# A change to a kernel

A Trainium2 kernel in Tile. Each change is traced through the code before it is run; then its result is given, and at the end why.

## The inputs

From the reference program:

~~~python
D_MODEL = 1024
BATCH = 1
SEQ = 512
DEPTH = 2
CTX_LEN = 256
GRID_W = 64
HEAD_DIM = 64
ROPE_THETA = 10000.0
QBLK = 128
EPS = 1e-6
A_HEADS = (D_MODEL // 2) // HEAD_DIM
A_KV_HEADS = A_HEADS // 4
A_WIDTH = A_HEADS * HEAD_DIM
B_WIDTH = D_MODEL - A_WIDTH
CONV_WIDTH = 31
AB_IN = A_WIDTH + 2 * A_KV_HEADS * HEAD_DIM + 2 * B_WIDTH
C_HEADS = (D_MODEL // 2) // HEAD_DIM
C_KV_HEADS = C_HEADS // 4
C_WIDTH = C_HEADS * HEAD_DIM
WINDOW = 128
D_WIDTH = D_MODEL - C_WIDTH
POOL_SIZES = (2, 4, 8, 16)
POOL_GROUP_WIDTH = D_WIDTH // len(POOL_SIZES)
CD_IN = C_WIDTH + 2 * C_KV_HEADS * HEAD_DIM + D_WIDTH
N_EXPERT_GROUPS = 4
EXPERTS_PER_GROUP = 8
N_EXPERTS = N_EXPERT_GROUPS * EXPERTS_PER_GROUP
TOP_K_INNER = 2
D_EXPERT = D_MODEL // 2
MOE_BLOCK = 128
kernel_name = 'hybrid_dit_gqa_conformer_swa_pool_hmoe'
~~~

The reference program's inputs, by name, type and shape:

~~~text
x: float32 [1, 512, 1024]
c: float32 [1, 1024]
ctx: float32 [1, 256, 1024]
c_ctx: float32 [1024]
mod_w: float32 [2, 1024, 6144]
mod_b: float32 [2, 6144]
ln1_g: float32 [2, 1024]
ln2_g: float32 [2, 1024]
w_in_ab: float32 [1, 1024, 1792]
w_out_ab: float32 [1, 1024, 1024]
q_norm_a: float32 [1, 64]
k_norm_a: float32 [1, 64]
conv_w: float32 [1, 31, 512]
conv_b: float32 [1, 512]
conv_ln_g: float32 [1, 512]
conv_ln_b: float32 [1, 512]
w_in_cd: float32 [1, 1024, 1280]
w_out_cd: float32 [1, 1024, 1024]
q_norm_c: float32 [1, 64]
k_norm_c: float32 [1, 64]
sink_c: float32 [1, 8]
pool_w: float32 [1, 4, 128, 128]
pool_scale: float32 [1, 512]
rt_grp_w: float32 [2, 1024, 4]
rt_grp_b: float32 [2, 4]
rt_exp_w: float32 [2, 1024, 32]
rt_exp_b: float32 [2, 32]
ex_gate: float32 [2, 32, 1024, 512]
ex_up: float32 [2, 32, 1024, 512]
ex_down: float32 [2, 32, 512, 1024]
~~~

## The kernel

This version passes the check below. Parts that the changes do not touch are left out, as marked.

~~~python
from contextlib import ExitStack
import concourse.bass as bass
import concourse.tile as tile
from concourse import mybir
from concourse._compat import with_exitstack
F32 = mybir.dt.float32
F32R = mybir.dt.float32r
BF = mybir.dt.bfloat16
I32 = mybir.dt.int32
AF = mybir.ActivationFunctionType
OP = mybir.AluOpType
AX = mybir.AxisListType
# ... lines 13 to 16 left out
D = 1024
KT = D // 128
NX, NC = 512, 256
XT, CT = NX // 128, NC // 128
NTK = NX + NC
TT = XT + CT
EPS = 1e-6
NE, NG, EPG, FE = 32, 4, 8, 512
# ... lines 25 to 38 left out
def const_layout():
    cols, off = {}, 0
    for name, n in (("id", 128), ("s2", 2), ("iota", 256),
# ... lines 42 to 48 left out
def hybrid_dit_kernel(ctx: ExitStack, tc: tile.TileContext, a, out, dbg=None):
# ... lines 50 to 54 left out
    keep = ctx.enter_context(tc.tile_pool(name="keep", bufs=1))
# ... lines 56 to 89 left out
    def X(t):
        return Xs[t]
    def x_tiles(*ts):
        if 0 in ts:
            xa = keep.tile([128, XT, D], F32, tag="X0", name="X0", bufs=1)
            Xs.update((t, xa[:, t, :]) for t in range(XT))
        for t in range(XT, TT):
            if t in ts:
                Xs[t] = keep.tile([128, D], F32, tag=f"X{t}", name=f"X{t}", bufs=1)
# ... lines 99 to 124 left out
    def tok(t):
        return slice(t * 128, (t + 1) * 128)
    def gemv(l, ch, w):
# ... lines 128 to 134 left out
        rows = keep.tile([128, 512], F32, tag="mrows", name="mrows", bufs=1)
        nc.vector.tensor_copy(rows, ps)
        def finish():
            pt = sm("mpt")
            for b in range(4):
                nc.tensor.matmul(pt[:, 2 * b:2 * b + 2], rows[:, b * 128:(b + 1) * 128], C("s2"), start=True, stop=True)
# ... lines 141 to 149 left out
    rowD = [{n: dram.tile([2, D], F32, name=f"row{n}{l}") for n in ("g1", "A2", "B2", "g2")} for l in range(2)]
# ... lines 151 to 166 left out
    def row_bcast(l, name, r, dst):
        nc.sync.dma_start(dst, rowD[l][name][r:r + 1, :].to_broadcast([128, D]))
# ... lines 169 to 178 left out
    def rstd_of(work, src, junk):
        return rpow(work, square_sum(work, src, junk), 1, 1.0 / D)
    class Split:
# ... lines 182 to 187 left out
        def high(self, t):
            hi = pages.new("wh", F32R)
            nc.scalar.activation(hi, t, AF.Copy)
            self.parts[0].append(hi)
        def low(self, t, eng=nc.vector):
            lo = pages.new("wl", F32R)
            eng.tensor_tensor(lo, t, self.parts[0][len(self.parts[1])].bitcast(F32), OP.subtract)
            self.parts[1].append(lo)
# ... lines 196 to 220 left out
    def qk_norm(l, t, ps, withq, v, work, room=None, fill=lambda n: None):
# ... lines 222 to 234 left out
        nc.scalar.activation(v[:, t, :], ps[:, 640:768], AF.Copy)
        ss = work.tile([128, 10], F32, tag="qss", name="qss", bufs=2)
        nc.vector.tensor_reduce(ss[:, :nh], t1[:, :nh, :], AX.X, OP.add)
# ... lines 238 to 241 left out
    def qk_rotate(l, t, n0, qn, W, mid):
# ... lines 243 to 262 left out
        if withq:
            nc.scalar.activation(qs[:, :, 0, :].bitcast(F32R), qn[:, 0:8, :], AF.Copy)
        nc.scalar.activation(ks[:, :, 0:2, :].bitcast(F32R), kn, AF.Copy)
        if withq:
            nc.vector.tensor_tensor(qs[:, :, 1, :].bitcast(F32R), qn[:, 0:8, :], qs[:, :, 0, :], OP.subtract)
        nc.vector.tensor_tensor(ks[:, :, 2:4, :].bitcast(F32R), kn, ks[:, :, 0:2, :], OP.subtract)
        return qs, ks
    def qk_trans(t, parts, QS, KS):
        qs, ks = parts
        pq = []
        if qs is not None:
            for g in range(2):
# ... lines 275 to 277 left out
                nc.scalar.activation(QS(t)[:, 4 * g:4 * g + 4, :], ps.rearrange("p (j n) -> p j n", j=4), AF.Copy)
# ... lines 279 to 282 left out
    class Attention:
        def __init__(self, l, work, units, QS, KS, v, oT, extra, between=lambda i: None):
# ... lines 285 to 287 left out
            for i in range(n + 2):
# ... lines 289 to 317 left out
                if q:
                    nc.scalar.activation(self.out(q["j"], q["t"]), q["o"][:, 0:128], AF.Copy)
# ... lines 320 to 324 left out
        def scores(self, u):
# ... lines 326 to 334 left out
            u["span"] = slice(k0, 768)
# ... lines 336 to 349 left out
        def maxi(self, u, h):
            nm = u["nm"][:, h:h + 1]
            nc.vector.tensor_reduce(nm, u["S"][h][:, u["span"]], AX.X, OP.max, negate=True)
# ... lines 353 to 369 left out
        def trans(self, u):
# ... lines 371 to 373 left out
            for c0 in range(0, 2 * nk, 4):
                ps = sm("ptp")
                n = min(4, 2 * nk - c0)
                for c in range(c0, c0 + n):
                    nc.tensor.transpose(ps[:, (c - c0) * 128:(c - c0 + 1) * 128],
                                        u["P"][c // nk][:, c % nk * 128:(c % nk + 1) * 128], ident)
                u["tp"].append((ps, c0, n))
        def evac(self, u, g):
            if g < len(u["tp"]):
                ps, c0, n = u["tp"][g]
                dst, src = u["pT"][:, c0:c0 + n, :], ps[:, :n * 128].rearrange("p (c n) -> p c n", n=128)
                nc.scalar.activation(dst, src, AF.Copy)
# ... lines 386 to 392 left out
    hD = [dram.tile([NTK, D], F32, name=f"hD{l}") for l in range(2)]
    yD = [dram.tile([NTK * 4, 512], F32, name=f"yD{l}") for l in range(2)]
    A2s = [None, None]
    class OutProj:
        def __init__(self, l, work, tiles, wo, feat, pre_a, pre_b, after_products, router, more):
            self.l, self.work, self.wo, self.feat, self.router = l, work, wo, feat, router
            nt = len(tiles)
            self.f = {}
            self.b = {}
            for r in range(1 - l, -1, -1):
                for name in ("g1", "A2", "B2")[:3 - 2 * l]:
                    b = self.b[name, r] = pages.new(name) if r else work.tile([128, D], F32, name=f"{name}b")
# ... lines 405 to 407 left out
            for i in range(nt):
# ... lines 409 to 413 left out
                if i + 2 < nt:
# ... lines 415 to 417 left out
                if i + 1 < nt:
# ... lines 419 to 433 left out
                if i + 2 < nt:
                    pre_b(tiles[i + 2])
                self.mm(s, S[s], 5, 8)
                if i == nt - 1:
# ... lines 438 to 450 left out
        def parts(self, t):
# ... lines 452 to 455 left out
            for src in self.feat(t):
                n = src.shape[1]
                nc.scalar.activation(fh[:, o:o + n, :], src, AF.Copy)
                nc.vector.tensor_tensor(fl[:, o:o + n, :], src, fh[:, o:o + n, :].bitcast(F32), OP.subtract)
# ... lines 460 to 469 left out
        def chain_a(self, t, s):
            work, r = self.work, 0 if t < XT else 1
            tmp = s["tmp"] = work.tile([128, D], F32, tag="otmp", name="otmp", bufs=1)
            for h in range(2):
                c = slice(h * 512, (h + 1) * 512)
                nc.vector.tensor_tensor(tmp[:, c], s["ps"][:, c], self.b["g1", r][:, c], OP.mult)
                nc.vector.tensor_tensor(X(t)[:, c], X(t)[:, c], tmp[:, c], OP.add)
        def chain_b(self, t, s):
            r = 0 if t < XT else 1
            hT = s["hT"] = self.work.tile([128, KT, 128], F32, tag="h2T", name="h2T", bufs=1)
            for h in range(2):
                tp = sm("h2p")
                for i in range(4):
                    k = h * 4 + i
                    nc.tensor.transpose(tp[:, i * 128:(i + 1) * 128], X(t)[:, k * 128:(k + 1) * 128], ident)
                for i in range(4):
# ... lines 486 to 489 left out
                    else:
                        nc.scalar.activation(hT[:, k, :], src, AF.Copy, scale=g)
            s["rs"] = rstd_of(self.work, X(t), s["tmp"])
# ... lines 493 to 498 left out
        def rows_a(self, t, s, eng):
            s["x2"] = self.work.tile([128, D], F32, tag="x2", name="x2", bufs=1)
            if self.l == 0:
                eng.tensor_tensor(s["x2"], X(t), self.b["A2", 0 if t < XT else 1], OP.mult)
        def rows_b(self, t, s):
# ... lines 504 to 506 left out
            else:
                nc.scalar.activation(x2, X(t), AF.Copy, scale=s["rs"][:, 0:1])
# ... lines 509 to 518 left out
    def proj(ps, h, tk, w, o, n, ks=range(KT)):
        for k in ks:
            for c, (x, p) in enumerate(((0, 0), (0, 1), (1, 0))):
                nc.tensor.matmul(ps[:, o:o + n], h(x, k, tk), w(p, k, 0, n), start=(k == 0 and c == 0),
# ... lines 523 to 550 left out
    class Conv:
# ... lines 552 to 554 left out
        def add(self, ct):
# ... lines 556 to 561 left out
            def ptap(i):
                if i == TAPS - PTAPS:
# ... lines 564 to 566 left out
                    nc.scalar.activation(self.part[ct], glu[:, ct, i:i + CW], AF.Copy, scale=w(i))
                else:
                    t = self.work.tile([128, CW], F32, tag="prod", name="prod", bufs=2)
                    nc.scalar.activation(t, glu[:, ct, i:i + CW], AF.Copy, scale=w(i))
# ... lines 571 to 591 left out
    def mixer_ab(more, after_products):
        with pool_of("m0") as m0:
            pages.add(m0, "M", 4)
            acc = m0.tile([128, 4 * CW], F32, name="acc")
            xn = [pages.new("xn") for _ in range(3)] + [acc[:, i * D:(i + 1) * D] for i in range(3)]
# ... lines 597 to 600 left out
            def ln_a(t, work, tag, bufs):
# ... lines 602 to 610 left out
                nc.vector.tensor_scalar(yn, ps, mv[:, 0:1], rs[:, 0:1], op0=OP.subtract, op1=OP.mult)
# ... lines 612 to 618 left out
            with pool_of("m0r", "right") as mr, pool_of("m0h") as mh:
                hi = mh.tile([128, KT, NTK], F32R, name="hi")
# ... lines 621 to 623 left out
                with pool_of("m0a") as work:
                    last_q, KS = mixer_ab_in(work, xn, hi, v, glu, conv)
                with pool_of("m0b") as work:
                    def last(i):
# ... lines 628 to 631 left out
                    wo = mixer_ab_att(work, lambda t: hi[:, :, tok(t)], KS, v, oT, conv, last_q, last)
# ... lines 633 to 639 left out
        for t in range(TT):
            dump(f"X0{t}", X(t))
        return slot
    def mixer_ab_in(work, xn, hi, v, glu, conv):
        la = keep.tile([128, 5, NTK], F32R, tag="X0", name="la", bufs=1)
        lows = [la[:, k, :] for k in range(5)]
        lows += [keep.tile([128, NTK], F32R, tag=f"X{t}", name=f"l{t}", bufs=1) for t in range(XT, TT)]
        def h(x, k, tk):
            return lows[k][:, tk] if x else hi[:, k, tk]
# ... lines 649 to 675 left out
        def conv_k(k):
# ... lines 677 to 683 left out
            nc.vector.tensor_copy(hi[:, k, :], hf)
            eng = nc.gpsimd if k % 2 else nc.vector
            eng.tensor_tensor(lows[k], hf, hi[:, k, :].bitcast(F32), OP.subtract)
        def mm_u(ct, b, ps, w, ks):
            col = (2 * (ct % 2) + b) * 128
            for k in ks:
                for c, (p, x) in enumerate(((0, 0), (0, 1), (1, 0))):
                    for o, n in ((0, NX), (NX, NC)):
                        nc.tensor.matmul(ps[:, o:o + n], w(p, k, col, 128), h(x, k, slice(o, o + n)),
# ... lines 693 to 761 left out
        for i in range(TT):
# ... lines 763 to 783 left out
            if i > 1:
                qk_trans(seq[i - 2], Q[i - 2], lambda t: hi[:, :, tok(t)], la)
# ... lines 786 to 792 left out
        def last(i):
            qk_trans(seq[i], Q[i], lambda t: hi[:, :, tok(t)], la)
            pages.done(rooms[i])
        return [lambda i=i: last(i) for i in (4, 5)], la
    mods = []
    def mixer_ab_att(work, QS, KS, v, oT, conv, last_q, last):
# ... lines 799 to 805 left out
        def rows():
# ... lines 807 to 811 left out
        def extra(i):
# ... lines 813 to 820 left out
            if i % 2 == 0 and n < len(jobs):
# ... lines 822 to 824 left out
                if n == 4:
                    fin.append(rows)
                if n == 6:
                    fin.append(lambda: mod_rows(0, "g2", modT[:, 0, 40:48, :]))
                if n >= len(jobs) - 2:
                    hh = n - len(jobs) + 2
                    wo[hh] = Split(raw[hh], 512)
                    st.extend((wo[hh], t) for t in raw[hh])
# ... lines 833 to 842 left out
            if len(units) - 2 <= i <= len(units):
                last(i - len(units) + 2)
# ... lines 845 to 863 left out
    class Router:
        def __init__(self, l, nt, pool):
            self.l, self.nt = l, nt
            self.LG = pool.tile([128, nt, 36], F32, name="LG")
            self.O = pool.tile([128, 2 * nt, NE], BF, name="O")
            self.sums = pool.tile([128, NE], BF, name="sums")
            self.rank = pool.tile([128, 2 * nt], F32, name="rank")
            self.m = pool.tile([128, 2, nt], F32, name="m")
# ... lines 872 to 876 left out
        def select(self, t):
            T, LG = self.temp, self.LG[:, t, :]
            gl, el = LG[:, 0:4], LG[:, 4:36].rearrange("p (g e) -> p g e", g=NG)
            gm, sc, g2, pen, em = T(1, "gm"), T(4, "sc"), T(1, "g2"), T(4, "pen"), T(NE, "em")
            nc.vector.tensor_reduce(gm, gl, AX.X, OP.max)
            nc.vector.scalar_tensor_tensor(sc, gl, gm, C("r4"), OP.is_ge, OP.mult)
            nc.vector.tensor_reduce(g2, sc, AX.X, OP.max)
            nc.vector.tensor_scalar(pen, sc, g2, NEG, op0=OP.is_lt, op1=OP.mult)
            nc.vector.tensor_tensor(em.rearrange("p (g e) -> p g e", g=NG), el, pen[:, :, None].to_broadcast([128, NG, EPG]), OP.add)
            for k in range(2):
                m, sc2, b, o = self.m[:, k, t:t + 1], T(NE, "sc2"), T(1, "b"), self.O[:, 2 * t + k, :]
                nc.vector.tensor_reduce(m, em, AX.X, OP.max)
                nc.vector.scalar_tensor_tensor(sc2, em, m, C("r32"), OP.is_equal, OP.mult)
                nc.vector.tensor_reduce(b, sc2, AX.X, OP.max)
                nc.vector.tensor_scalar(o, sc2, b, None, op0=OP.is_equal)
# ... lines 892 to 894 left out
            O2 = self.O[:, 2 * t:2 * t + 2, :]
# ... lines 896 to 899 left out
        def ranks(self, t):
            O2 = self.O[:, 2 * t:2 * t + 2, :]
# ... lines 902 to 908 left out
            rank = self.rank[:, 2 * t:2 * t + 2]
            nc.vector.tensor_reduce(rank, rk, AX.X, OP.add)
            self.eq = self.work.tile([128, 2, 256], BF, tag="r_eq", name="eq", bufs=1)
            for k in range(2):
                nc.vector.tensor_scalar(self.eq[:, k, :], C("iota"), rank[:, k:k + 1], None, op0=OP.is_equal)
# ... lines 914 to 930 left out
        def finish(self):
            val, T = self.val, self.temp
            tk, row = (T(2 * NE, n).rearrange("p (b e) -> p b e", b=2) for n in ("tk", "row"))
            nc.vector.scalar_tensor_tensor(tk, val[:, :, 1, :], 128.0, val[:, :, 0, :], OP.mult, OP.add)
            for q in range(2):
                src = tk[q * 64:(q + 1) * 64].rearrange("p b (g q i) -> p b g q i", g=2, q=2)[:, :, :, q, :]
# ... lines 937 to 945 left out
            nc.vector.scalar_tensor_tensor(sidx, tk, 4.0, row, OP.mult, OP.add)
        def weights(self, work):
            nt, gl = self.nt, self.LG[:, :, 0:4]
            T = lambda shape, name: work.tile([128] + shape, F32, name=name)
            gm, gd, gs, d, ex = T([nt], "wgm"), T([nt, 4], "wgd"), T([nt], "wgs"), T([nt], "wd"), T([nt], "wex")
            nc.vector.tensor_reduce(gm, gl, AX.X, OP.max)
            nc.vector.tensor_tensor(gd, gl, gm[:, :, None].to_broadcast([128, nt, 4]), OP.subtract)
            nc.vector.tensor_tensor(d, self.m[:, 1, :], self.m[:, 0, :], OP.subtract)
            nc.scalar.activation(gd, gd, AF.Exp)
            nc.scalar.activation(ex, d, AF.Exp)
            nc.vector.tensor_reduce(gs, gd, AX.X, OP.add)
            nc.vector.scalar_tensor_tensor(d, ex, 1.0, gs, OP.add, OP.mult)
            nc.vector.reciprocal(wt[:, :nt, 0], d)
            nc.vector.tensor_tensor(wt[:, :nt, 1], wt[:, :nt, 0], ex, OP.mult)
        def slots(self, pool, work):
            nt, val = self.nt, self.val
            self.iota = pool.tile([128, nt * 128], F32, name="iotaf")
            it = work.tile([128, nt * 128], I32, tag="ys", name="iotai", bufs=1)
            nc.gpsimd.iota(it, pattern=[[1, nt * 128]], base=0, channel_multiplier=0)
            nc.gpsimd.tensor_copy(self.iota, it)
            self.tokp = pool.tile([128, 2, NE // 2], F32, name="tokp")
            nc.vector.tensor_copy(self.tokp, gidx)
# ... lines 968 to 970 left out
            ow = work.tile([128, 2 * nt, NE], F32, tag="hi", name="ow", bufs=1)
            nc.vector.tensor_tensor(ow, self.O, wt[:, :nt, :].rearrange("p t k -> p (t k)")[:, :, None].to_broadcast([128, 2 * nt, NE]),
                                    OP.mult)
            ps = sm("wps")
            for b in range(2):
                for i in range(2 * nt):
                    eq = work.tile([128, 128], F32, name="eqf", bufs=2, tag="eqf")
                    nc.vector.tensor_scalar(eq, C("iota")[:, b * 128:(b + 1) * 128], self.rank[:, i:i + 1], None, op0=OP.is_equal)
                    nc.tensor.matmul(ps[:, b * NE:(b + 1) * NE], eq, ow[:, i, :], start=(i == 0), stop=(i == 2 * nt - 1))
            self.ws = pool.tile([128, 2, NE], F32, name="ws")
            nc.vector.tensor_copy(self.ws, ps[:, :2 * NE].rearrange("p (b e) -> p b e", b=2))
# ... lines 982 to 987 left out
    def moe(run, tail):
        l, nt = run.l, run.nt
        with pool_of(f"moe{l}") as pool:
            pages.add(pool, "S", NS[l])
            run.pools.append(pool)
            r = run.route
# ... lines 994 to 997 left out
            with pool_of(f"moew{l}") as run.wp:
# ... lines 999 to 1001 left out
    class Experts:
        def __init__(self, l, nt, pools):
            self.l, self.nt, self.ntok, self.g2b, self.pools = l, nt, nt * 128, [], pools
# ... lines 1005 to 1009 left out
        def router(self, work):
            self.route.work = work
            return self.route
# ... lines 1013 to 1016 left out
                self.W.setdefault((n, i), []).append(t)
                queue.dma_start(t, a["ex"][self.l, order[n], i, p])
                most = most and most - 1
        def used(self, *chunks):
            for c in chunks:
                pages.done(self.W.pop(c))
            self.ahead()
        def buffers(self, pool):
            self.pool = pool
            self.gu = big("gu")[:, :].rearrange("p (b n) -> p b n", b=2)
            self.yy = big("yy")[:, :].rearrange("p (b n) -> p b n", b=2)
            self.Xg = [[pool.tile([128, D], F32, name=f"Xg{b}{i}") for i in range(n)] for b, n in ((0, 3), (1, 1))]
            for t in self.Xg[0] + self.Xg[1]:
                nc.scalar.activation(t, zeros.to_broadcast([128, D]), AF.Copy)
            for ps in (self.gu, self.yy):
                nc.scalar.activation(ps.rearrange("p b n -> p (b n)"), zeros.to_broadcast([128, D]), AF.Copy)
        def gather(self, dst, idx):
            nc.gpsimd.indirect_dma_start(out=dst[:, :], out_offset=None, in_=hD[self.l][:self.ntok, :],
                                         in_offset=bass.IndirectOffsetOnAxis(ap=idx, axis=0),
                                         bounds_check=self.ntok - 1, oob_is_err=False)
        def scatter(self, b, idx):
            ys = self.wp.tile([128, 512], F32, tag=f"ys{b}", name=f"ys{b}", bufs=(3, 1)[b])
            nc.scalar.activation(ys, self.yy[:, b, :], AF.Copy)
            return lambda: self.store(ys, idx)
        def store(self, ys, idx):
            st = nc.gpsimd.indirect_dma_start(out=yD[self.l][:4 * self.ntok, :],
                                              out_offset=bass.IndirectOffsetOnAxis(ap=idx, axis=0),
                                              in_=ys[:, :], in_offset=None, bounds_check=4 * self.ntok - 1, oob_is_err=False)
            for s in self.stores:
                tc.declare_no_dep(st.ins, s, reason="rows of other assignments")
            self.stores.append(st.ins)
        def scaled(self, dst, b, w, c):
            rows = slice(c * 64, (c + 1) * 64)
            nc.vector.scalar_tensor_tensor(dst, self.yy[rows, b, :], w[rows], self.g2b[0][rows, c * 512:(c + 1) * 512], OP.mult, OP.mult)
# ... lines 1051 to 1072 stand in the diff
                    self.add(t, c, ps)
# ... lines 1074 to 1081 stand in the diff
            nc.gpsimd.tensor_tensor(lo, ys, hi.bitcast(F32), OP.subtract)
            for t in range(self.nt):
                for c in range(2):
                    rows = slice(c * 64, (c + 1) * 64)
                    ps = sm("cmb")
                    for i, y in enumerate((hi, lo)):
                        nc.tensor.matmul(ps, oh[rows, tok(t)], y[rows], start=(i == 0), stop=(i == 1))
                    self.add(t, c, ps)
        def transposed(self, src, b, n):
            xt = self.wp.tile([128, KT, 128], F32, tag=f"xt{b}", name=f"xt{b}", bufs=n)
            for h in range(2):
                ps = sm("xtp")
                for k in range(4):
                    nc.tensor.transpose(ps[:, k * 128:(k + 1) * 128], src[:, (h * 4 + k) * 128:(h * 4 + k + 1) * 128], ident)
                if self.l == 1:
                    modulate_T(1, 0, h, ps, xt)
                    continue
                dst = xt[:, h * 4:h * 4 + 4, :]
                ps = ps.rearrange("p (k n) -> p k n", k=4)
                if h:
                    nc.vector.tensor_copy(dst, ps)
                else:
                    nc.scalar.activation(dst, ps, AF.Copy)
            return xt
        def mm_gate_up(self, b, xt, q, w):
            for k in range(KT):
                for c in range(2):
                    nc.tensor.matmul(self.gu[c * 64:(c + 1) * 64, b, :], xt[:, k, q * 64:(q + 1) * 64],
# ... lines 1110 to 1116 stand in the diff
        def hidden_T(self, hh, nb):
            ps = sm("htp")
# ... lines 1119 to 1125 stand in the diff
            for f in range(4):
                for c in range(2):
                    nc.tensor.matmul(self.yy[c * 64:(c + 1) * 64, b, :], t[:, b, f % 2, f // 2, :],
                                     w[f][:, c * 512:(c + 1) * 512], start=(f == 0), stop=(f == 3))
        def main(self):
            W, Xg = self.W, self.Xg
            xT, hT = {}, {}
            NP = NE // 2
            def pair_col(t, m):
                c = (m % 2) * 8 + m // 2
                return t[:, c:c + 1]
            def gather0(m):
                self.gather(Xg[0][m % 3], pair_col(gidx[:, 0], m))
            def gather1(m):
                c = (m % 2) * 8 + m // 2
                when(cntp[0:1, c:c + 1], [POOL], lambda: self.gather(Xg[1][0], pair_col(gidx[:, 1], m)))
            def trans(m, b):
                xT[m, b] = self.transposed(Xg[b][m % 3 if b == 0 else 0], b, 2 - b)
            def down(n):
                t = hT.pop(n)
# ... lines 1146 to 1152 stand in the diff
                        self.block(1, r.ws[:, 1, e:e + 1], r.tok[:, 1, e:e + 1])
                    when(cnti[0:1, e:e + 1], COMPUTE, second)
                    self.used((n, 2))
                    return
                when(cnti[0:1, e:e + 1], [PE], lambda: self.mm_down(1, t, W[n, 2]))
                self.used((n, 2))
                self.scatter(0, sidx[:, 0, e:e + 1])()
                st = self.scatter(1, sidx[:, 1, e:e + 1])
                when(cnti[0:1, e:e + 1], [POOL], st)
            gather0(0)
            gather1(0)
            gather0(1)
            gather0(2)
            self.ahead(queue=nc.gpsimd)
            self.route.weights(self.wp)
            over = self.overflow(self.pool, self.route.cnt)
            if self.l == 1:
                self.route.slots(self.pool, self.wp)
            trans(0, 0)
            trans(0, 1)
            gather1(1)
# ... lines 1174 to 1183 stand in the diff
                hh = self.hidden(2)
                if n % 2 and m + 1 < NP:
                    trans(m + 1, 0)
                    trans(m + 1, 1)
                    if m + 3 < NP:
                        gather0(m + 3)
                    if m + 2 < NP:
# ... lines 1191 to 1204 stand in the diff
                row_bcast(self.l, "g2", len(self.g2b), t)
                self.g2b.append(t)
        def overflow(self, rp, cnt):
            nlev = (self.ntok - 2 * BLK) // BLK
            over = rp.tile([128, NE, nlev], F32, name="over")
            nc.vector.tensor_tensor(over, cnt[:, :, None].to_broadcast([128, NE, nlev]),
                                    C("lev")[:, None, :nlev].to_broadcast([128, NE, nlev]), OP.is_gt)
            self.nblk = rp.tile([128, NE], F32, name="nblk")
            nc.vector.tensor_reduce(self.nblk, over, AX.X, OP.add)
            tot = rp.tile([128, 1], F32, name="tot")
            nc.vector.tensor_reduce(tot, self.nblk, AX.X, OP.add)
            toti = rp.tile([128, 1], I32, name="toti")
            nc.vector.tensor_copy(toti, tot)
            return toti
        def rest(self, rp, toti, O, rank, nt):
            l, ns, nblk, Xr = self.l, 2 * nt, self.nblk, self.Xg[0][0]
            W = [pages.new("w") for _ in range(12)]
            nrest = nc.values_load(toti[0:1, 0:1], min_val=0, max_val=MAXOVF,
                                   skip_runtime_bounds_check_because="24 blocks of 64 hold all the assignments")
            with tc.If(nrest > 0):
                cum = [rp.tile([128, NE], F32, name=f"cum{i}") for i in range(2)]
                nc.vector.tensor_copy(cum[0], nblk)
                cur = 0
                for step in (1, 2, 4, 8, 16):
                    nc.vector.tensor_copy(cum[1 - cur][:, :step], cum[cur][:, :step])
                    nc.vector.tensor_tensor(cum[1 - cur][:, step:], cum[cur][:, step:], cum[cur][:, :NE - step], OP.add)
                    cur = 1 - cur
                inc = cum[cur]
                exc = cum[1 - cur]
                nc.vector.tensor_tensor(exc, inc, nblk, OP.subtract)
                spare = dict(tag="ys0", bufs=3) if l == 0 else dict(tag="ys", bufs=1)
                cmp = rp.tile([128, MAXOVF, NE], BF, name="cmp", **spare)
                nc.vector.tensor_tensor(cmp, inc[:, None, :].to_broadcast([128, MAXOVF, NE]),
                                        C("blk")[:, :, None].to_broadcast([128, MAXOVF, NE]), OP.is_le)
                bexp = rp.tile([128, MAXOVF], F32, name="bexp")
                nc.vector.tensor_reduce(bexp, cmp, AX.X, OP.add)
# ... lines 1241 to 1243 left out
                ob = rp.tile([128, ns, NE], F32, name="ob", **spare)
                nc.vector.tensor_tensor(ob, O, exc[:, None, :].to_broadcast([128, ns, NE]), OP.mult)
                slot = rp.tile([128, ns], F32, name="slot")
                nc.vector.tensor_reduce(slot, ob, AX.X, OP.add)
                nc.vector.scalar_tensor_tensor(slot, slot, float(BLK), rank, OP.mult, OP.add)
                low = rp.tile([128, ns], F32, name="low")
                nc.vector.tensor_scalar(low, rank, float(2 * BLK), BIG, op0=OP.is_lt, op1=OP.mult)
                sloti = rp.tile([128, ns], I32, name="sloti")
                nc.vector.scalar_tensor_tensor(sloti, slot, -float(2 * BLK), low, OP.add, OP.add)
                rows = rp.tile([128, ns], I32, name="rows")
                nc.gpsimd.iota(rows, pattern=[[512, nt], [2, 2]], base=0, channel_multiplier=4)
                fill = rp.tile([128, MAXOVF * BLK // 128], I32, name="fill")
                nc.vector.memset(fill, int(BIG))
                nc.gpsimd.dma_start(ovf[l].rearrange("(p n) o -> p (n o)", p=128), fill)
                if l == 1:
                    nc.gpsimd.dma_start(wD.rearrange("(t p k) o -> p t (k o)", p=128, k=2), wt[:, :nt, :])
                for s in range(ns):
                    nc.gpsimd.indirect_dma_start(out=ovf[l][:, :],
                                                 out_offset=bass.IndirectOffsetOnAxis(ap=sloti[:, s:s + 1], axis=0),
                                                 in_=rows[:, s:s + 1], in_offset=None,
                                                 bounds_check=MAXOVF * BLK - 1, oob_is_err=False)
                with tc.For_i(0, nrest, 1) as i:
                    e = nc.values_load(bexpi[0:1, bass.ds(i, 1)], engines=SP_ONLY, min_val=0, max_val=NE - 1,
                                       skip_runtime_bounds_check_because="clamped above")
                    for c in range(12):
                        nc.sync.dma_start(W[c], a["ex"][l, bass.ds(e, 1), c // 4, c % 4].rearrange("o p n -> (o p) n"))
                    r = rp.tile([128, 1], I32, name="r")
                    for h in range(2):
                        nc.sync.dma_start(r[h * 64:(h + 1) * 64, :], ovf[l][bass.ds(i * BLK, BLK), :])
                    rf = rp.tile([128, 3], F32, name="rf")
                    nc.vector.tensor_copy(rf[:, 0:1], r)
                    ri = rp.tile([128, 2], I32, name="ri")
                    nc.vector.tensor_tensor(ri[:, 0:1], rf[:, 0:1], C("half"), OP.add)
                    nc.vector.tensor_scalar(ri[:, 1:2], r, 2, None, op0=OP.arith_shift_right)
                    nc.gpsimd.indirect_dma_start(out=Xr[:, :], out_offset=None, in_=hD[l][:self.ntok, :],
                                                 in_offset=bass.IndirectOffsetOnAxis(ap=ri[:, 1:2], axis=0),
# ... lines 1280 to 1286 stand in the diff
                        nc.vector.tensor_scalar(ri[:, 0:1], r, 1, None, op0=OP.arith_shift_right)
                        nc.vector.memset(rf[:, 2:3], 0.0)
                        nc.gpsimd.indirect_dma_start(out=rf[:, 2:3], out_offset=None, in_=wD[:, :],
                                                     in_offset=bass.IndirectOffsetOnAxis(ap=ri[:, 0:1], axis=0),
                                                     bounds_check=2 * self.ntok - 1, oob_is_err=False)
                        self.block(0, rf[:, 2:3], rf[:, 1:2])
                    else:
                        self.rest_store(rp, ri)
            pages.done(W)
        def rest_store(self, rp, ri):
            ys = rp.tile([128, 512], F32, tag="ys1", name="ysr", bufs=1)
            nc.scalar.activation(ys, self.yy[:, 0, :], AF.Copy)
            nc.gpsimd.indirect_dma_start(out=yD[self.l][:4 * self.ntok, :],
                                         out_offset=bass.IndirectOffsetOnAxis(ap=ri[:, 0:1], axis=0),
                                         in_=ys[:, :], in_offset=None, bounds_check=4 * self.ntok - 1,
                                         oob_is_err=False)
    def combine_load(l, t):
        y = [pages.new("y") for _ in range(2)]
        src = yD[l][t * 512:(t + 1) * 512, :].rearrange("(p k q) n -> p k (q n)", k=2, q=2)
        for k in range(2):
            nc.sync.dma_start(y[k], src[:, k, :])
        return y
    def combine(t, y, g2b, eng=nc.vector):
        nc.scalar.activation(y[0], y[0], AF.Copy, scale=wt[:, t, 0:1])
        nc.vector.scalar_tensor_tensor(y[0], y[1], wt[:, t, 1:2], y[0], OP.mult, OP.add)
        eng.tensor_tensor(y[0], y[0], g2b[0 if t < XT else 1], OP.mult)
        nc.vector.tensor_tensor(X(t), X(t), y[0], OP.add)
    PAD = 8
    def mixer_cd(g2b, more, after_products):
        with pool_of("m1") as m1:
            Qs = {}
            def QS(t):
                if t not in Qs:
                    Qs[t] = pages.new("QS1", F32R, (128, 8, 128), [keep, m1])
# ... lines 1321 to 1324 left out
            with pool_of("m1k") as mk:
                KS = mk.tile([128, 4, NTK], F32R, name="KS1")
                us = mk.tile([128, 4, NX + 2 * PAD], F32, name="us")
                with pool_of("m1a") as work:
                    pages.add(work, "E", 9)
                    last = mixer_cd_in(m1, mk, g2b, QS, KS, v, us)
                    pages.drop(work)
                with pool_of("m1b") as work:
                    wo = mixer_cd_att(work, QS, KS, v, us, oT, uT, last)
# ... lines 1334 to 1341 left out
    def mixer_cd_in(m1, mk, g2b, QS, KS, v, us):
# ... lines 1343 to 1349 left out
        def rows(t, eng=nc.vector, then=lambda: None):
            y = Y[t]
            combine(t, y, g2b, eng)
            then()
            ss = square_sum(mk, X(t), y[1])
            def normed():
                rs = rpow(mk, ss, 1, 1.0 / D)
                nc.vector.tensor_scalar(y[0], X(t), rs[:, 0:1], None, op0=OP.mult)
                if t >= XT:
                    pages.free.append((keep, f"X{t}"))
# ... lines 1360 to 1362 left out
        def trans(t):
# ... lines 1364 to 1372 left out
            hi = pages.new("hi", F32R, (128, KT, 128))
            pages.done(y[0:1])
            lo = pages.new("lo", F32R, (128, KT, 128))
            for g in range(2):
# ... lines 1377 to 1383 left out
                ks = slice(4 * g, 4 * g + 4)
                nc.vector.tensor_copy(hi[:, ks, :], hf[:, ks, :])
                nc.vector.tensor_tensor(lo[:, ks, :], hf[:, ks, :], hi[:, ks, :].bitcast(F32), OP.subtract)
            pages.done(y[1:2])
            Y[t] = hi, lo
        def u_trans(t):
# ... lines 1390 to 1392 left out
            nc.scalar.activation(us[:, :, PAD + t * 128:PAD + (t + 1) * 128], ps.rearrange("p (g n) -> p g n", g=4), AF.Copy)
# ... lines 1394 to 1396 left out
        def h(t):
            return lambda x, k, tk: Y[t][x][:, k, :]
# ... lines 1399 to 1417 left out
        rows(seq[0], then=lambda: highs(wq, slice(0, 2)))()
        highs(wq, slice(2, 4))
        lows(wq)
        trans(seq[0])
        rows(seq[1])()
        for i, t in enumerate(seq):
            P[t] = big("qps")
            qkv(t, i)
            if i == 0:
                highs(wu, slice(0, 4))
# ... lines 1428 to 1440 left out
            def fill(n):
                if i + 2 < TT:
                    nxt.append(rows(seq[i + 2], nc.vector))
# ... lines 1444 to 1450 left out
            if t < XT:
                U[t] = mk.tile([128, 512], F32, tag="ut", name="ut", bufs=2)
                nc.scalar.activation(U[t], pu, AF.Copy)
# ... lines 1454 to 1458 left out
        def last():
            qk_trans(seq[-1], Q[seq[-1]], QS, KS)
            u_trans(seq[-1])
        return rotate, last
    def pool_sum(work, g, us, w):
# ... lines 1464 to 1473 left out
        def centre():
            q = work.tile([128, NX], F32, tag="q", name="q", bufs=2)
            nc.vector.scalar_tensor_tensor(q[:, 16:NX - 16], r[:, 16:NX - 16], 1.0 / w, u[:, 16:NX - 16], OP.mult, OP.subtract)
            for o, i0 in ((0, 0), (NX - 16, 16)):
                nc.vector.tensor_tensor(q[:, o:o + 16], r[:, o:o + 16], ic[:, i0:i0 + 16], OP.mult)
                nc.vector.tensor_tensor(q[:, o:o + 16], q[:, o:o + 16], u[:, o:o + 16], OP.subtract)
            return q
        return centre
    def mixer_cd_att(work, QS, KS, v, us, oT, uT, last):
# ... lines 1483 to 1489 left out
        def rows():
# ... lines 1491 to 1493 left out
        def extra(i):
# ... lines 1495 to 1497 left out
            if i == 1:
                last[0]()
            if i == 2:
                last[1]()
# ... lines 1502 to 1505 left out
            if 0 <= n < len(jobs):
# ... lines 1507 to 1511 left out
                if n == 6:
                    fin.append(rows)
                if n == 7:
                    fin.append(lambda: mod_rows(1, "g2", modT[:, 1, 40:48, :]))
                if n >= len(jobs) - 2:
                    hh = n - len(jobs) + 2
                    wo[hh] = Split(raw[hh], 512)
                    st.extend((wo[hh], t) for t in raw[hh])
# ... lines 1520 to 1523 left out
        def pool(g):
            mean = pool_sum(work, g, us, POOLS[g])
            def mix(q):
# ... lines 1527 to 1530 left out
                nc.scalar.activation(uT[g // 2][:, g % 2, :], py, AF.Copy, scale=plsc[:, g:g + 1])
# ... lines 1532 to 1541 left out
        units = [(j, t) for t in range(XT) for j in range(4)]
        Attention(1, work, units, QS, KS, v, oT, extra, between)
        for f in low:
            f()
        for w, t in st:
            w.step(t)
        return wo
    right = [ExitStack(), ExitStack()]
    def extra_slot(l):
        gp = right[0].enter_context(pool_of(f"route{l}", "right"))
        p = right[1].enter_context(pool_of(f"x4{l}", "right"))
        pages.add(p, "T", NT[l])
        nt = TT if l == 0 else XT
        run = Experts(l, nt, [keep, p])
        run.route = Router(l, nt, gp)
        run.ahead(spare=(5, 2)[l])
        runs.append(run)
        return run
    runs, first = [], []
    def next_weights():
        first.append(load(a["w_in_cd"][0], 2, [keep], nc.scalar))
    def before_experts():
        runs[1].gates()
        runs[1].ahead(FIRST[0])
    def close_slot():
        for t in list(pages.held.values()):
            if t[1][0] is runs[-1].pools[1]:
                pages.done([t[0]])
        pages.drop(runs[-1].pools[1])
        right[1].close()
        right[0].close()
    run = mixer_ab(lambda: extra_slot(0), lambda: runs[0].ahead(FIRST[0]))
    moe(run, next_weights)
# ... lines 1575 to 1582 stand in the diff
    f = np.float32
    c = np.zeros((128, NCONST), f)
    def put(name, v):
        o, n = CONST[name]
        c[:, o:o + n] = np.asarray(v, f).reshape(-1, n)
    p = np.arange(128)
    put("id", np.eye(128))
    put("iota", np.concatenate([p % 64, 64 + p % 64])[None])
    put("s2", np.stack([p % 32 == 0, p % 32 == 1], 1))
    row = np.repeat(np.arange(NX // 64, dtype=f), 64)
    col = np.tile(np.arange(64, dtype=f), NX // 64)
    inv = f(10000.0) ** (-np.arange(16, dtype=f) / f(16))
    ang = np.concatenate([row[:, None] * inv, col[:, None] * inv], -1).astype(f)
    for name, fn in (("cos", np.cos), ("sin", np.sin)):
        put(name, fn(ang).astype(f).reshape(XT, 128, 32).transpose(1, 0, 2).reshape(128, -1))
    put("r4", np.arange(4, 0, -1)[None])
    put("r32", np.arange(32, 0, -1)[None])
    put("p", p[:, None])
    put("half32k", 32768 + (p >= 64)[:, None])
    put("half", (p >= 64)[:, None])
    put("blk", np.arange(MAXOVF)[None])
    put("lev", 2 * BLK + BLK * np.arange(10)[None])
    ic = []
    t = np.arange(NX)
    for w in POOLS:
        lo = np.clip(t - w // 2, 0, NX)
        hi = np.clip(t - w // 2 + w, 0, NX)
        v = (f(1.0) / (hi - lo).astype(f))
        ic += [v[:16], v[-16:]]
    put("icnt", np.concatenate(ic)[None])
    return c
def layouts(i):
    import numpy as np
    i = {k: np.asarray(v) for k, v in i.items()}
    def rows(w, n=D):
# ... lines 1618 to 1633 left out
    mw = rows(i["mod_w"])
# ... lines 1635 to 1639 left out
    ug = np.stack([u.reshape(D, 4, 128), g.reshape(D, 4, 128)], 2).reshape(D, 2, 512)
    w4 = np.zeros((4, 4, 128, PAGE), wa.dtype)
    w4[0:3] = paged(rows(np.stack([ug[:, 0], ug[:, 1], q])))
    w4[3, :2] = paged(rows(kv))
# ... lines 1644 to 1646 left out
    w3[0, :2] = paged(rows(wc[:, 512:768]))
    w3[1] = paged(rows(pairs(wc[:, :512])))
    w3[2] = paged(rows(wc[:, 768:]))
    o["w_in_cd"] = w3
    wo = np.stack([i["w_out_ab"][0], i["w_out_cd"][0]])
    att = wo[:, :512].reshape(2, 2, 4, 64, D).transpose(0, 2, 1, 3, 4).reshape(2, 512, D)
    wo = rows(np.concatenate([att, wo[:, 512:]], 1))
# ... lines 1654 to 1661 left out
    rt = rows(np.concatenate([i["rt_grp_w"], i["rt_exp_w"]], 2))
    o["rt_w"] = rt.transpose(1, 0, 2, 3).reshape(128, -1)
    gt = rows(i["ex_gate"]).reshape(2, NE, 128, KT, 2, 256)
    up = rows(i["ex_up"]).reshape(2, NE, 128, KT, 2, 256)
# ... lines 1666 to 1670 left out
    ex[:, :, 2] = paged(rows(i["ex_down"]))
    o["ex"] = ex
    return {k: np.ascontiguousarray(v) for k, v in o.items()}
def kernel(**inputs):
# ... lines 1675 to 1684 left out
    out = nc.dram_tensor("out_0_dram", (NX, D), _mybir.dt.float32, kind="ExternalOutput").ap()
# ... lines 1686 to 1688 left out
    return r.results[0]["out_0_dram"].reshape(1, NX, D)
~~~

## The check

Each version is built for the chip and then run in the instruction-level simulator with its race detector on. The run must end, and the outputs must be finite and agree with the reference within bounds. A version can fail by a data race, a semaphore race, a deadlock, NaN or inf, wrong values, a read of memory that it has not written, or a refusal by the build. The simulator fills memory that was never written with NaN and refuses most reads of bytes that still belong to an earlier tile. Tile gives a tile its slot at its first write; tiles of one tag take their slots in the order in which the code first writes them, while other ready work may be reordered; a deadlock over slots is found when the kernel is built.

## Change 1, to the kernel above

~~~diff
--- before.py
+++ after.py
@@ -1051,22 +1051,29 @@
         def add(self, t, c, ps):
             x = X(t)[:, c * 512:(c + 1) * 512]
             nc.vector.tensor_tensor(x, x, ps, OP.add)
-        def result(self, n, eng):
+        def result(self, n):
             q, e = n % 2, order[n]
             if q == 0:
                 self.hi, self.lo = (self.wp.tile([128, D], F32R, tag=nm, name=nm, bufs=1) for nm in ("hi", "lo"))
             ys = self.wp.tile([128, D], F32, tag="ys", name="ys", bufs=1)
             rows = slice(q * 64, (q + 1) * 64)
+            halves = [slice(c * 512, (c + 1) * 512) for c in range(2)]
             for c in range(2):
-                self.scaled(ys[rows, c * 512:(c + 1) * 512], 0, self.route.ws[:, 0, e:e + 1], c)
-            nc.scalar.activation(self.hi[rows], ys[rows], AF.Copy)
-            eng.tensor_tensor(self.lo[rows], ys[rows], self.hi[rows].bitcast(F32), OP.subtract)
-        def combine(self, m):
-            c0 = (m % 2) * 8 + m // 2
+                self.scaled(ys[rows, halves[c]], 0, self.route.ws[:, 0, e:e + 1], c)
+            last = n == NE - 1
+            for c in halves if last else [slice(0, D)]:
+                nc.scalar.activation(self.hi[rows, c], ys[rows, c], AF.Copy)
+                (nc.vector if last else nc.gpsimd).tensor_tensor(self.lo[rows, c], ys[rows, c], self.hi[rows, c].bitcast(F32), OP.subtract)
+        def onehot(self, tk):
             oh = self.wp.tile([128, self.ntok], F32R, tag="oh", name="oh", bufs=1)
-            nc.vector.tensor_scalar(oh, self.route.iota, self.route.tokp[:, 0, c0:c0 + 1], None, op0=OP.is_equal)
-            for t in range(self.nt):
-                for c in range(2):
+            nc.vector.tensor_scalar(oh, self.route.iota, tk, None, op0=OP.is_equal)
+            return oh
+        def pair_onehot(self, m):
+            c = (m % 2) * 8 + m // 2
+            return self.onehot(self.route.tokp[:, 0, c:c + 1])
+        def combine(self, oh):
+            for c in range(2):
+                for t in range(self.nt):
                     ps = sm("cmb")
                     for i, y in enumerate((self.hi, self.lo)):
                         nc.tensor.matmul(ps, oh[:, tok(t)], y[:, c * 512:(c + 1) * 512], start=(i == 0), stop=(i == 1))
@@ -1074,8 +1081,7 @@
         def block(self, b, w, tk):
             hi, lo = (self.wp.tile([128, 512], F32R, tag=nm, name=nm, bufs=1) for nm in ("bhi", "blo"))
             ys = self.wp.tile([128, D], F32, tag="ys", name="ys", bufs=1)[:, 0:512]
-            oh = self.wp.tile([128, self.ntok], F32R, tag="oh", name="oh", bufs=1)
-            nc.vector.tensor_scalar(oh, self.route.iota, tk, None, op0=OP.is_equal)
+            oh = self.onehot(tk)
             for c in range(2):
                 self.scaled(ys[c * 64:(c + 1) * 64], b, w, c)
             nc.scalar.activation(hi, ys, AF.Copy)
@@ -1110,7 +1116,7 @@
                                      w[k][:, c * 512:(c + 1) * 512], start=(k == 0), stop=(k == KT - 1))
         def hidden(self, nb, tag="hh"):
             sg = self.wp.tile([128, 2, 256], F32, tag="sg", name="sg", bufs=1)
-            hh = self.wp.tile([128, nb, 256], F32, tag=tag, name="hh", bufs=1)
+            hh = self.wp.tile([128, 2, 256], F32, tag=tag, name="hh", bufs=1)
             nc.scalar.activation(sg[:, :nb], self.gu[:, :nb, 0:256], AF.Silu)
             nc.vector.tensor_tensor(hh[:, :nb], sg[:, :nb], self.gu[:, :nb, 256:512], OP.mult)
             return hh
@@ -1119,7 +1125,7 @@
             for b in range(nb):
                 for c in range(2):
                     nc.tensor.transpose(ps[:, (2 * b + c) * 128:(2 * b + c + 1) * 128], hh[:, b, c * 128:(c + 1) * 128], ident)
-            t = self.wp.tile([128, 2, 2, 2, 64], F32, tag="ht", name="ht", bufs=1)
+            t = self.wp.tile([128, 2, 2, 2, 64], F32, tag="ht", name="ht", bufs=1 + self.l)
             nc.vector.tensor_copy(t[:, :nb].rearrange("p b c g n -> p (b c g n)"), ps[:, :nb * 256])
             return t
         def mm_down(self, b, t, w):
@@ -1146,7 +1152,7 @@
                 e = order[n]
                 self.mm_down(0, t, W[n, 2])
                 if self.l == 1:
-                    self.result(n, nc.gpsimd if n < NE - 1 else nc.vector)
+                    self.result(n)
                     r = self.route
                     def second():
                         self.mm_down(1, t, W[n, 2])
@@ -1174,10 +1180,12 @@
             for n in range(NE):
                 m, e = n // 2, order[n]
                 w = W[n, 0] + W[n, 1]
+                if n == NE - 1 and self.l == 1:
+                    self.rest(self.wp, over, self.route.O, self.route.rank, self.nt)
                 self.mm_gate_up(0, xT[m, 0], n % 2, w)
                 when(cnti[0:1, e:e + 1], [PE], lambda: self.mm_gate_up(1, xT[m, 1], n % 2, w))
                 if self.l == 1 and n % 2 and m > 0:
-                    self.combine(m - 1)
+                    self.combine(self.pair_onehot(m - 1))
                 self.used((n, 0), (n, 1))
                 if self.l == 0 and n >= NE - 2:
                     self.gates()
@@ -1191,14 +1199,18 @@
                         gather1(m + 2)
                 if n:
                     down(n - 1)
-                if n == NE - 1:
+                if n == NE - 1 and self.l == 0:
                     self.rest(self.wp, over, self.route.O, self.route.rank, self.nt)
                 hT[n] = self.hidden_T(hh, 2)
-            down(NE - 1)
             if self.l == 0:
+                down(NE - 1)
                 self.gates()
             else:
-                self.combine(NP - 1)
+                down(NE - 1)
+                self.combine(self.pair_onehot(NP - 1))
+                for c in range(2):
+                    for t in range(self.nt):
+                        nc.scalar.dma_start(out[t * 128:(t + 1) * 128, c * 512:(c + 1) * 512], X(t)[:, c * 512:(c + 1) * 512])
         def gates(self):
             while len(self.g2b) < 1 + (self.nt > XT) and any(p[0] is keep for p in pages.free):
                 t = pages.new("g2b", pools=[keep])
@@ -1280,7 +1292,7 @@
                                                  bounds_check=self.ntok - 1, oob_is_err=False)
                     xt = self.transposed(Xr, 1, 1)
                     self.mm_gate_up(0, xt, 0, W[0:8])
-                    t = self.hidden_T(self.hidden(1, "hhr"), 1)
+                    t = self.hidden_T(self.hidden(1, ("hhr", "hh")[l]), 1)
                     self.mm_down(0, t, W[8:12])
                     if l == 1:
                         nc.vector.tensor_copy(rf[:, 1:2], ri[:, 1:2])
@@ -1575,8 +1587,6 @@
     close_slot()
     run = mixer_cd(run.g2b, lambda: extra_slot(1), before_experts)
     moe(run, lambda: None)
-    for t in range(XT):
-        nc.scalar.dma_start(out[t * 128:(t + 1) * 128, :], X(t))
     close_slot()
 def constants():
     import numpy as np
~~~

### Trace

**Step 1. Hunks.**
- `add` unchanged. `result(n)` loses `eng`. At n = 31 it converts ys to hi and lo in two column halves on Vector, otherwise in one piece on GpSimd. Tags hi, lo, ys.
- `onehot` and `pair_onehot` are split out, tag oh, bufs=1. `combine(oh)` now has c outside and t inside.
- `block` calls `self.onehot(tk)`.
- `hidden` always allocates `[128, 2, 256]`, tag hh or the one passed in.
- `hidden_T`: tag ht has `bufs=1 + self.l`, so 2 slots in layer 1.
- `down` calls `self.result(n)`.
- Main loop: in layer 1 `self.rest(...)` moves from after `down(30)` in trip n = 31 to the head of that trip, before `mm_gate_up`. Layer 0 keeps the old place.
- Tail: combine of pair 15, then stores of `out` by column half from the scalar queue. The old stores after `moe` are removed.
- `rest`: tag for the hidden tile is hhr in layer 0 and hh in layer 1.

**Step 2. `result`.** For n = 30: q = 0, so hi and lo are new tiles, and rows 0:64 are written over columns 0:1024 with `slice(0, D)`. For n = 31: q = 1, and rows 64:128 are written as columns 0:512 and then 512:1024. All bytes of hi and lo are written before `combine` reads them. The operands are SBUF to SBUF on Vector, each starting at partition 64, so in the same quadrant. For the earlier n the engine is `nc.gpsimd`, with no PSUM operand. This closes.

**Step 3. `onehot` and `combine`.** `tokp[:, 0, c:c + 1]` with c = (m % 2)*8 + m//2 is the old column. For m = 14, c = 7; for m = 15, c = 15. `block` passes `tk`, as before. In `combine`, each (t, c) adds its own product once to X(t)[:, c half], so the swapped loops sum the same values. The accumulation group has start at i = 0 and stop at i = 1 on a new `cmb` tile. Values hold.

**Step 4. hi and lo across the moved rest.** Are pair 14's hi and lo still intact when `combine` for m - 1 = 14 runs at n = 31, after rest? `block` takes tags bhi and blo, not hi and lo. `result(30)`, which takes new hi and lo, comes from `down(30)`, after that combine. They stay intact. Tags ys and oh have no reader left over from before rest: `result(29)` ended with ys in trip 30, oh of pair 13 was last read in trip 29, and the `block` of `down(29)` takes and reads its own ys and oh in trip 30.

**Step 5. hh and ht.** Trip 30 makes hh and then `hT[30] = self.hidden_T(hh, 2)`, after which hh has no reader. At n = 31 rest takes hh (one slot, free), and the later `self.hidden(2)` takes it again. For ht: hT[30] lives until `down(30)`, after rest. Rest's ht takes the second slot because of `bufs=1 + self.l`. hT[31] is first written after `down(30)`, when hT[30] has been read. Two slots suffice. The hh shape widens only for `nb` = 1, and the reads are `[:, :nb]`.

**Step 6. gu and yy.** Rest writes bank 0 of gu and of yy. At the head of trip 31 gu[:, 0] has been read by `hidden` of trip 30, and yy[:, 0] by `result(29)` in trip 30. Trip 31 rewrites gu with `start=(k == 0)` afterwards. No live partial sum is overwritten.

**Step 7. Xr.** `Xr = self.Xg[0][0]`. Pair 15 was gathered into Xg[0][15 % 3] = Xg[0][0], and read by `trans(15, 0)` in trip 29. Rest's gather comes after that read. No later gather uses it. This closes too.

**Step 8. xt1.** Rest calls `xt = self.transposed(Xr, 1, 1)`, which allocates `self.wp.tile([128, KT, 128], F32, tag="xt1", ..., bufs=1)`. Which tile holds that one slot at the head of trip 31?
- Before the loop: `trans(0, 1)` makes xT[0, 1] with b = 1, so tag xt1, bufs 2 - 1 = 1.
- Trip 1 (m = 0): `mm_gate_up(1, xT[0, 1], 1, w)` reads it, then `trans(1, 1)` takes the slot. This order is sound.
- Trip 29 (m = 14): m + 1 = 15 < 16, so `trans(15, 1)` takes the slot.
- Trip 30: `mm_gate_up(1, xT[15, 1], 0, w)` reads columns 0:64.
- Trip 31, head: rest writes a new xt1 tile inside `tc.For_i`.
- Trip 31, after it: `when(cnti[0:1, e:e + 1], [PE], lambda: self.mm_gate_up(1, xT[m, 1], n % 2, w))` with m = 15 and q = 1 reads columns 64:128 of xT[15, 1].

The tile xT[15, 1] is therefore released only after a read that stands behind rest, while rest's xt1 needs that release for its first write. In the old order rest stood after this read, so the slot was free.

**Step 9. Can the later read be hoisted?** It is a conditional PE block after the `tc.If(nrest > 0)` block in the code. Bank 1 of gu is not written by rest, so no value ties the two together. But the pending slot request is inside the If and the loop, which are scheduled as one discrete unit with nothing from outside between. The read could help only if its whole conditional block moved ahead of the If. Nothing printed does that; how the builder would order two control blocks cannot be settled from these lines. In code order the slot wait closes a cycle: rest's transposed copy waits for the release, the release for the n = 31 read, and the read for rest to end.

**Step 10. xt0.** `xT[15, 0]` has tag xt0, which rest does not use. Only b = 1 collides.

**Step 11. Weight pages.** `W = [pages.new("w") for _ in range(12)]` now runs while chunks (30,2), (31,0), (31,1) and (31,2) are held, 16 pages, where formerly only (31,2) was, 4 pages. NS[1], NT[1] and the body of `pages.new` are left out, so whether 28 pages exist is not shown. No finding rests on this.

**Step 12. Tail.** `down(31)` precedes `combine(self.pair_onehot(15))`, then the stores read X(t) halves after the adds. The eight destination blocks are disjoint and cover 512 x 1024. The scalar queue is legal for a plain DMA, and tracked tile reads order it after the adds. `self.rest` adds to X before this. The output is complete.

**Step 13. Forecast.** The certain fault in code order is the single slot of xt1, requested by rest while xT[15, 1] still has its n = 31 reader ahead. It would be met at build time, before any value exists. A shortage of pages is only possible and unseen. The forecast is a deadlock over slots found by the build.

Verdict before the run: it deadlocks (chance of passing: 7 in 100).

### Result

The version deadlocked.

~~~text
DeadlockException: Deadlock detected!
Tile xt1_17041 (needed by I-16942, BassTileConditionalBlock from kernel.py::1236) is waiting for a slot of tag 'xt1' (without tag= or offset=, a tile's tag is its name) of pool 'moew1' (bufs=1); all of that tag's slots are held by xt1_16702.
If the tiles on a line above must be live at the same time, raise bufs= for their tag or give some of them another tag.
  line 1696, in kernel: with _tile.TileContext(nc) as tc:
~~~

## Trying a fix

Step 8 found this fault. `xt1_16702` is xT[15, 1], the one slot's holder in pool `moew1`; `xt1_17041` is the tile that the moved `rest` requests, and I-16942 is its conditional block. Tag xt0 already has two slots, one free after trip 29.

~~~diff
--- before.py
+++ after.py
@@ -1291,5 +1291,5 @@
                                                  in_offset=bass.IndirectOffsetOnAxis(ap=ri[:, 1:2], axis=0),
                                                  bounds_check=self.ntok - 1, oob_is_err=False)
-                    xt = self.transposed(Xr, 1, 1)
+                    xt = self.transposed(Xr, 0, 2)
                     self.mm_gate_up(0, xt, 0, W[0:8])
                     t = self.hidden_T(self.hidden(1, ("hhr", "hh")[l]), 1)
~~~

xT[14, 0] is last read by `mm_gate_up` in trip 29, so its xt0 slot is free while xT[15, 0] keeps the other. The shape and `bufs=2` match `trans`, so the space total is unchanged, and layer 0 has both xt0 readers behind it. The remaining risk is a second slot or page cycle hidden by the first, since 16 weight pages are held beside the 12 new ones; ys, oh, hh and ht recount cleanly. Chance of passing: 85 in 100.

The patched version passed the check.

The pass confirms that the moved `rest` fits with the slots of xt0 and that the check finds no second fault behind the first, in a build and simulation, as the patched version was not run on a chip. The patch cures the fault for the check and keeps the whole change. It also moves layer 0's `rest` to xt0, which the fault did not require. A second xt1 slot would be another place, for 4 KiB more per partition, if the pool has that room, which the printed lines do not show.

## Why change 1 failed

The rule is in the message and in `tile(..., tag=f"xt{b}", bufs=n)`: tiles of one tag share its slots, and a conditional block that needs a slot cannot start while all of that tag's slots are held by tiles whose last readers stand behind it. In the passing kernel `rest` came after both `mm_gate_up` calls of trip n = 31, so the slot could be released first.

On a chip. The build stops while the instructions are being ordered, so no program exists and nothing reaches a chip.

The trace in hindsight. Step 8 decided it and holds. Step 9's doubt, whether the later read could be moved ahead of the If, is settled for this build: it ended in the deadlock.

Step 1 is false where it says that n = 31 "converts ys to hi and lo in two column halves on Vector", and where it gives GpSimd the earlier conversions in one piece: `nc.scalar.activation` writes `hi` in every trip, and only the subtraction for `lo` is on Vector or GpSimd.

Step 11's possible page shortage rested on left-out lines. The patched version keeps the moved `rest` and its 12 pages and passes, so it is not a fault there.

To carry over. When a call is moved ahead of the last reader of a tile, list every tag that the call allocates, with its buffer count, and check that each tag has a slot, or slots enough where the call takes several tiles from it, whose holder is last used before the new place, above all when the request sits inside a conditional block.
